# A change to a kernel

A Trainium2 kernel in Tile. Each change is traced through the code before it is run; then its result is given, and at the end why.

## The inputs

From the reference program:

~~~python
D_MODEL = 1024
BATCH = 1
SEQ = 128
DEPTH = 2
DEC_BATCH = 1
DEC_SEQ = 256
PAST_LEN = 128
GRID_W = 64
ATT_HEADS = 8
ATT_KV_HEADS = 2
ATT_GROUP = ATT_HEADS // ATT_KV_HEADS
HEAD_DIM = 64
WINDOW = 128
ATT_BLOCK = 128
ROPE_BASE = 10000.0
GLA_HEADS = 4
GLA_DK = 64
GLA_DV = 128
GLA_RANK = 16
GLA_TAU = 16.0
GLA_CHUNK = 64
POOL_GROUPS = 4
POOL_GROUP_DIM = 128
POOL_WINDOWS = (2, 4, 8, 16)
D_FF = -(-8 * D_MODEL // (3 * 256)) * 256
ATT_Q = ATT_HEADS * HEAD_DIM
ATT_KV = ATT_KV_HEADS * HEAD_DIM
GLA_QK = GLA_HEADS * GLA_DK
GLA_VW = GLA_HEADS * GLA_DV
POOL_W = POOL_GROUPS * POOL_GROUP_DIM
IN_SPLITS = (ATT_Q, ATT_KV, ATT_KV, GLA_QK, GLA_QK, GLA_VW, GLA_VW, GLA_RANK, GLA_RANK, POOL_W, D_MODEL, D_MODEL, D_MODEL)
IN_WIDTH = sum(IN_SPLITS)
EPS = 1e-6
NEG = -1e30
kernel_name = 'hybrid_dit_prefix_ctx_step'
_drawn_inputs = setup_inputs
def setup_inputs(seed: int = 0) -> dict:
    key = jax.random.key(seed)
    ks = jax.random.split(key, 32)
    f32 = jnp.float32
    nrm = lambda k, shape, s: jax.random.normal(k, shape, f32) * s
    gain = lambda k, shape: 1.0 + 0.02 * jax.random.normal(k, shape, f32)
    D = D_MODEL
    return {
        'x_prompt': nrm(ks[0], (BATCH, SEQ, D), 1.0),
        'x_sample': nrm(ks[1], (DEC_BATCH, DEC_SEQ, D), 1.0),
        'c': nrm(ks[2], (DEC_BATCH, D), 1.0),
        'cache_k': nrm(ks[3], (DEC_BATCH, DEPTH, PAST_LEN, ATT_KV_HEADS, HEAD_DIM), 1.0),
        'cache_v': nrm(ks[4], (DEC_BATCH, DEPTH, PAST_LEN, ATT_KV_HEADS, HEAD_DIM), 1.0),
        'state_gla': nrm(ks[5], (DEC_BATCH, DEPTH, 2, GLA_HEADS, GLA_DK, GLA_DV), 1.0),
        'c_ctx': nrm(ks[6], (D,), 1.0),
        'w_in': nrm(ks[7], (DEPTH, D, IN_WIDTH), D ** -0.5),
        'g_qn': gain(ks[8], (DEPTH, HEAD_DIM)),
        'g_kn': gain(ks[9], (DEPTH, HEAD_DIM)),
        'att_sink': nrm(ks[10], (DEPTH, ATT_HEADS), 0.5),
        'w_gate2': nrm(ks[11], (DEPTH, 2, GLA_RANK, GLA_QK), GLA_RANK ** -0.5),
        'b_gate2': nrm(ks[12], (DEPTH, 2, GLA_QK), 0.1),
        'g_gla_out': gain(ks[13], (DEPTH, GLA_DV)),
        'w_pool': nrm(ks[14], (DEPTH, POOL_GROUPS, POOL_GROUP_DIM, POOL_GROUP_DIM), POOL_GROUP_DIM ** -0.5),
        'pool_scale': 1.0 + 0.1 * jax.random.normal(ks[15], (DEPTH, POOL_W), f32),
        'w_br_a': nrm(ks[16], (DEPTH, ATT_Q, D), ATT_Q ** -0.5),
        'w_br_b': nrm(ks[17], (DEPTH, GLA_VW, D), GLA_VW ** -0.5),
        'w_br_c': nrm(ks[18], (DEPTH, POOL_W, D), POOL_W ** -0.5),
        'w_out': nrm(ks[19], (DEPTH, D, D), D ** -0.5),
        'g_norm1': gain(ks[20], (DEPTH, D)),
        'g_norm2': gain(ks[21], (DEPTH, D)),
        'w_mod': nrm(ks[22], (DEPTH, D, 6 * D), D ** -0.5),
        'b_mod': nrm(ks[23], (DEPTH, 6 * D), 0.02),
        'w_ff_gate': nrm(ks[24], (DEPTH, D, D_FF), D ** -0.5),
        'w_ff_up': nrm(ks[25], (DEPTH, D, D_FF), D ** -0.5),
        'w_ff_down': nrm(ks[26], (DEPTH, D_FF, D), D_FF ** -0.5),
    }
def setup_inputs(seed=0):
    import zlib
    import numpy as np
    out = dict(_drawn_inputs(seed))
    spreads = {}
    factors = {'state_gla': 4.734,
     'g_qn': 24.329,
     'att_sink': 64.0,
     'g_gla_out': 7.114,
     'g_norm1': 2.952,
     'g_norm2': 2.8}
    for name, (base, spread) in spreads.items():
        noise = np.random.default_rng([zlib.crc32(name.encode()), seed]).standard_normal(out[name].shape)
        drawn = base * np.exp(spread * noise) if base else spread * noise
        out[name] = __import__('jax').numpy.asarray(drawn.astype(out[name].dtype))
    for name, factor in factors.items():
        out[name] = (out[name] * factor).astype(out[name].dtype)
    return out
~~~

## The kernel

This version passes the check below. Parts that the changes do not touch are left out, as marked.

~~~python
from contextlib import ExitStack
import concourse.bass as bass
import concourse.tile as tile
from concourse import mybir
from concourse._compat import with_exitstack
F32 = mybir.dt.float32
F32R = mybir.dt.float32r
U8 = mybir.dt.uint8
AF = mybir.ActivationFunctionType
ALU = mybir.AluOpType
AX = mybir.AxisListType
D = 1024
KT = D // 128
TC = 128
T = 384
NF = 22
L = 2
EPS = 1e-6
GLA_DV = 128
LEVELS = (128, 64, 32, 16, 8, 4, 2)
SEG = ((0, 128), (128, 384))
# ... lines 22 to 24 left out
class Kern:
# ... lines 26 to 28 left out
        self.sb = pool("sb", 1)
        self.ps = pool("ps", 1, space=bass.MemoryType.PSUM)
# ... lines 31 to 34 left out
        self.raw = {}
# ... lines 36 to 43 left out
        self.fillq = []
        self.accq = []
        self.low = []
# ... lines 47 to 49 left out
        self.modT = {}
        self.modfin = {}
# ... lines 52 to 54 left out
        self.held = []
    def nm(self, s):
        self.nctr += 1
        return f"{s}_{self.nctr}"
    def t(self, tag, shape, dt=F32, bufs=1):
        return self.sb.tile(shape, dt, tag=tag, name=self.nm(tag), bufs=bufs)
    def mid(self, i, shape, dt=F32):
        return self.t(f"m{i}", shape, dt)
    def ev(self):
        return self.t("ev", [128, T], bufs=4)
    def p(self, tag, shape=(128, 512), bufs=1):
        return self.ps.tile(list(shape), F32, tag=tag, name=self.nm(tag), bufs=bufs)
    def pd(self):
        return self.p("d", bufs=3)
    def psa(self, hold=False):
        while self.sa_i % 4 in self.held:
            self.sa_i += 1
        i = self.sa_i % 4
        self.sa_i += 1
        if hold:
            self.held.append(i)
        return self.p(f"s{i}")
# ... lines 77 to 83 left out
    def seg(self, units, fn, ticks=1):
        self.segs.append((units, fn, ticks))
    def run_low(self):
        low, self.low = self.low, []
# ... lines 88 to 137 left out
        for units, fn, ticks in self.segs:
# ... lines 139 to 156 left out
        for _ in range(n):
# ... lines 158 to 164 left out
    def flush(self):
        late, self.late = self.late, []
        self.mark = 0
        for f in late:
            f()
    def join(self, gen):
        self.flush()
        for _ in gen:
            self.flush()
        if gen in self.threads:
            self.threads.remove(gen)
    def mm3(self, ps, u, nk, xs, k0, first, last, col=0, width=128):
# ... lines 177 to 180 left out
        for w, xi in ((h, 0), (h, 1), (l, 0)):
            for k in range(nk):
                nc.tensor.matmul(ps, w[:, k * width + col:k * width + col + 128], xs[xi](k0 + k),
                                 start=first and n == 0, stop=last and n == tot - 1)
                n += 1
# ... lines 186 to 192 stand in the diff
            for ps, u in zip(pss, us):
                h, l = self.wt[u]
                nc.tensor.matmul(ps, h[:, c], xs[0](k), start=k == 0, stop=False)
                nc.tensor.matmul(ps, l[:, c], xs[0](k), start=False, stop=False)
# ... lines 197 to 202 stand in the diff
    def split_out(self, h, l, v):
        self.nc.scalar.activation(h, v, AF.Copy)
        self.late.append(lambda: self.nc.vector.tensor_tensor(l, v, h.bitcast(F32), op=ALU.subtract))
    def head(self):
        nc, a, t = self.nc, self.a, self.t
        ch = self.t("pr", [16, 128], bufs=4)
# ... lines 209 to 219 left out
        self.cst = t("cst", [128, 4])
        for i, v in enumerate((EPS, 1.0, 1.0 / D)):
            nc.vector.memset(self.cst[:, i:i + 1], v)
        self.sc = t("sc", [128, 8, 32])
        nc.vector.memset(self.sc, 0.0)
        self.one = t("one", [128, 128])
        nc.vector.memset(self.one, 1.0)
# ... lines 227 to 230 left out
        for i in (0, 33):
            nc.gpsimd.memset(self.pick[:, i:i + 1], 1.0)
        for i in (0, 34):
# ... lines 234 to 255 stand in the diff
            nc.scalar.activation(junk, self.xraw[c], AF.Square, accum_out=ss[:, c:c + 1])
        for n in range(3):
            self.x_t(n)
        rs = t("rs4", [128, 3])
        self.rsqrt_n(rs, ss, 3, 1.0 / D)
        self.dg0 = self.diag(rs)
    def x_t(self, n):
        nc = self.nc
        ps = self.psa()
# ... lines 265 to 267 left out
    def plan_start(self, rows, row_fn, load_gl):
        nc, a = self.nc, self.a
        st = {}
        w_mod = a["w_mod"][0]
        um, ur = {}, {}
        for n in range(KT + 1):
            if n < KT:
                um[n] = [self.unit(("mod0", n, v), self.w_cols(w_mod, v * D + n * 128), 0,
# ... lines 276 to 300 left out
        def post(n):
            raw = st.pop(n)
            pt = self.psa()
            for v in range(2):
                nc.tensor.transpose(pt[:, v * 128:v * 128 + 128], raw[:, v * 128:v * 128 + 128], self.ident)
            m = self.modT[0]
            ab = m[:, n:n + 9:8, :]
            src = pt[:, 0:256].rearrange("p (v j c) -> p v c j", v=2, j=4)[:, :, 0:2, :]
            nc.vector.tensor_reduce(ab, src, axis=AX.X, op=ALU.add)
            vec = self.vec[0]
            bm = vec[:, V_BMOD + n:V_BMOD + n + 9:8]
            nc.vector.tensor_tensor(ab, ab, bm.unsqueeze(2).to_broadcast([128, 2, 2]), op=ALU.add)
            nc.vector.tensor_scalar(m[:, 8 + n], m[:, 8 + n], 1.0, vec[:, V_N1 + n:V_N1 + n + 1],
                                    op0=ALU.add, op1=ALU.mult)
            self.hn(0, n, 8, 0, self.rs0)()
        self.modfin[0, 0] = self.modfin[0, 1] = iter(())
# ... lines 317 to 349 left out
        for _ in range(8):
# ... lines 351 to 357 left out
        for _ in range(8):
# ... lines 359 to 361 left out
    def prep_vec(self, l, part):
        nc = self.nc
        c0, c1 = ((0, V_N2), (V_N2, NV))[part]
        ps = self.psa()
# ... lines 366 to 373 left out
    def load_vec(self, l):
        nc, a = self.nc, self.a
        rows = lambda x: x.rearrange("(k p) -> k p", p=128)
        v = self.vraw[l, 0] = self.t("pr", [V_N2, 128], bufs=4)
        nc.sync.dma_start(v[V_BMOD:V_BMOD + 48], rows(a["b_mod"][l]))
        nc.sync.dma_start(v[V_N1:V_N1 + 8], rows(a["g_norm1"][l]))
        v = self.vraw[l, 1] = self.t("pr", [NV - V_N2, 128], bufs=4)
        at = lambda i, n=1: v[i - V_N2:i - V_N2 + n]
        q = nc.gpsimd
        q.dma_start(at(V_N2, 8), rows(a["g_norm2"][l]))
        q.dma_start(at(V_PS, 4), rows(a["pool_scale"][l]))
# ... lines 385 to 389 left out
    def mod_vec(self, l, v):
        st = {}
        def step(kt, mid):
# ... lines 393 to 400 stand in the diff
                                     start=kt == 0, stop=kt == KT - 1, tile_position=(0, 32 * j))
                if kt == KT - 1:
                    self.modfin[l, v] = self.spawn(self.mod_fin(l, v, st["ps"]))
            return [self.mod_unit(l, v, kt, mid)], fn, 0
        return [lambda mid, kt=kt: step(kt, mid) for kt in range(KT)]
    def mod_unit(self, l, v, kt, mid=None):
        return self.unit(("mod", l, v, kt), lambda tl: self.nc.sync.dma_start(
            tl, self.a["w_mod"][l][kt * 128:kt * 128 + 128, v * D:v * D + D]), 0, mid)
    def mod_vec_acc(self, l, v):
        st = {}
        def step(kt):
            def fn(u):
                nc = self.nc
                if kt == 0:
                    st["acc"] = [self.t(n, [128, 1024]) for n in ("P", "A")]
                for c, acc in enumerate(st["acc"]):
                    s = self.sc[:, kt, c:c + 1]
                    if kt == 0:
                        nc.vector.tensor_scalar(acc, self.raw[u], s, None, op0=ALU.mult)
                    else:
                        nc.vector.scalar_tensor_tensor(out=acc, in0=self.raw[u], scalar=s, in1=acc,
                                                       op0=ALU.mult, op1=ALU.add)
                if kt == KT - 1:
                    self.modfin[l, v] = self.spawn(fin())
            return [self.mod_unit(l, v, kt)], fn, 0
        def fin():
            yield
            yield
            ps = self.psa()
            for c, acc in enumerate(st["acc"]):
                for j in range(4):
                    self.nc.tensor.matmul(ps[32 * j:32 * j + 32, 0:256], self.pick[:, 32 * c:32 * c + 32],
                                          acc[:, j * 256:j * 256 + 256], start=c == 0, stop=c == 1,
                                          tile_position=(0, 32 * j))
            yield from self.mod_fin(l, v, ps)
        return [lambda kt=kt: step(kt) for kt in range(KT)]
    def filler(self, n=1):
        self.run_later(self.fill_units([None] * n), n)
    def fill_units(self, mids):
        return [self.fillq.pop(0)(m) for m in mids if self.fillq]
    def run_later(self, steps, n):
        for _ in range(min(n, len(steps))):
            self.seg(*steps.pop(0))
    def mod_fin(self, l, v, ps):
# ... lines 445 to 452 stand in the diff
            yield
        pt = self.psa()
        for b in range(2):
            nc.tensor.transpose(pt[:, b * 128:b * 128 + 128], raw[:, b * 128:b * 128 + 128], self.ident)
        m = self.modT[l]
# ... lines 458 to 461 left out
        nc.vector.tensor_tensor(dst, p4[:, :, :, 0:2], bm.unsqueeze(3).to_broadcast([128, 4, 2, 2]), op=ALU.add)
        if v == 1:
            self.scale1(l, 8, V_N1)
        elif v == 4:
            self.scale1(l, 32, V_N2)
        elif v in (2, 5):
            nc.vector.tensor_scalar(m[:, v * 8:v * 8 + 8], m[:, v * 8:v * 8 + 8], 0.5, None, op0=ALU.mult)
    def scale1(self, l, f, vg):
        m = self.modT[l]
        self.nc.vector.scalar_tensor_tensor(
# ... lines 472 to 490 stand in the diff
    def rsqrt_g(self, y, ms, n, scale, shape=lambda v: v):
        nc = self.nc
        r = self.t("rsmall", [128, 2, 48], bufs=1)
        v, t1 = r[:, 0, 0:n], r[:, 1, 0:n]
        nc.scalar.activation(shape(y), ms, AF.Sqrt, bias=self.cst[:, 0:1], scale=scale)
        yield
        nc.vector.tensor_scalar(shape(v), ms, scale, EPS, op0=ALU.mult, op1=ALU.add)
        nc.vector.reciprocal(y, y)
        nc.vector.tensor_tensor(t1, y, y, op=ALU.mult)
        nc.vector.tensor_tensor(t1, t1, v, op=ALU.mult)
        nc.vector.tensor_scalar(t1, t1, -0.5, 1.5, op0=ALU.mult, op1=ALU.add)
# ... lines 502 to 517 stand in the diff
                                     self.ident.unsqueeze(1).to_broadcast([128, 3, 128]),
                                     y.unsqueeze(2).to_broadcast([128, 3, 128]), op=ALU.mult)
        return dg
    def hn(self, l, n, fa, fb, rs):
        nc = self.nc
        m = self.modT[l]
        tmp = self.ev()
        for v, (c0, c1) in enumerate(SEG):
            nc.vector.scalar_tensor_tensor(out=tmp[:, c0:c1], in0=self.x[n][:, c0:c1],
                                           scalar=m[:, fa + n, v:v + 1], in1=rs[:, c0:c1],
                                           op0=ALU.mult, op1=ALU.mult)
        for v, (c0, c1) in enumerate(SEG):
            nc.scalar.activation(self.hh[n][:, c0:c1], tmp[:, c0:c1], AF.Identity, bias=m[:, fb + n, v:v + 1])
# ... lines 531 to 537 stand in the diff
                                               scalar=m[:, fb + n, v:v + 1],
# ... lines 539 to 556 stand in the diff
            nc.vector.scalar_tensor_tensor(out=self.x[n][:, c0:c1], in0=ps[:, c0:c1],
                                           scalar=self.modT[l][:, fg + n, v:v + 1], in1=self.x[n][:, c0:c1],
                                           op0=ALU.mult, op1=ALU.add)
    def gla_gates(self, l, gl, wg):
        nc = self.nc
        P = self.P = self.t("P", [128, 12, 129])
# ... lines 563 to 565 left out
        for q in range(4):
# ... lines 567 to 569 left out
            nc.tensor.matmul(ps, wg[:, q * 128:q * 128 + 128], gl)
            b = self.vec[l][:, V_BG + q:V_BG + q + 1]
            nc.scalar.activation(E[:, q, :], ps, AF.Abs, bias=b)
            nc.vector.tensor_scalar(N[:, q, :], ps, b, 0.0, op0=ALU.add, op1=ALU.min)
            if q % 2:
                nc.scalar.activation(E[:, q - 1:q + 1, :], E[:, q - 1:q + 1, :], AF.Exp, scale=-1.0)
# ... lines 576 to 588 left out
    def gla(self, l, st):
        nc, P = self.nc, self.P
        qk = st["qbkb"]
        qk2 = qk.rearrange("p (s i) t -> p s (i t)", s=2)
        A = self.t("A", [128, 12, 128])
# ... lines 594 to 606 left out
        ps = self.psg()
# ... lines 608 to 613 left out
        def subs(li):
            B = LEVELS[li]
            W = B // 2
# ... lines 617 to 635 left out
        def products(li):
            B = LEVELS[li]
# ... lines 638 to 702 left out
        nc.scalar.activation(Ek, Ek, AF.Exp, scale=1.0 / 16)
# ... lines 704 to 712 left out
        ps = self.psg()
# ... lines 714 to 744 left out
        for i in range(2):
            for c in range(2):
                cs = slice(c * 128, c * 128 + 128)
# ... lines 748 to 752 left out
        nc.scalar.activation(Qi, Qi, AF.Exp, scale=1.0 / 16)
# ... lines 754 to 760 left out
        tmp = self.mid(4, [128, 3, 512])
        rbs = st["rbs"]
        ss = self.t("ss", [128, 12])
        for c in range(3):
            pg = self.psg()
            for h in range(4):
# ... lines 767 to 769 left out
                if c:
                    cs = slice((c - 1) * 128, c * 128)
# ... lines 772 to 783 left out
        rs = self.t("rso", [128, 12])
# ... lines 785 to 794 left out
        for c in range(3):
# ... lines 796 to 798 left out
            cs = slice(c * 128, c * 128 + 128)
# ... lines 800 to 810 left out
        nc.vector.tensor_tensor(dst, src, cs, op=ALU.mult)
# ... lines 812 to 816 left out
        ps = self.psa()
# ... lines 818 to 823 left out
    def attn(self, l, st):
# ... lines 825 to 830 left out
        ps = self.psa()
# ... lines 832 to 840 left out
        ps = self.psa()
# ... lines 842 to 853 left out
        ps = self.psa()
# ... lines 855 to 857 left out
        kn = st["k"]
        nc.vector.tensor_tensor(kn, kn, ps[:, 0:T], op=ALU.mult)
        KA = st["KA"] = self.t("KA", [128, T])
# ... lines 861 to 864 left out
        ps = self.psa()
# ... lines 866 to 882 left out
        def score(u):
            blk, j, v = units[u]
            W = 128 if blk == 0 else 384
            kk = st["k"][:, 0:128] if blk == 0 else st["KA"]
# ... lines 887 to 894 left out
            nm = self.t("nm", [128, 4], bufs=4)
# ... lines 896 to 900 left out
        def expo(u):
            ps, nm, W, r, h = prob[u]
# ... lines 903 to 907 left out
        def scale(u):
            e, nm, W = prob[u]
# ... lines 910 to 912 left out
        def trans(u):
            blk, j, v = units[u]
            nk = 1 if blk == 0 else 3
            e = prob.pop(u)[0]
            if v == 0:
                pTs[u // 2] = self.t("pT", [128, 2, T], bufs=2)
            ps = self.psa()
            for c in range(nk):
                nc.tensor.transpose(ps[:, c * 128:c * 128 + 128], e[:, c * 128:c * 128 + 128], self.ident)
            nc.scalar.activation(pTs[u // 2][:, v, 0:nk * 128], ps[:, 0:nk * 128], AF.Copy)
        def pv(w):
            blk, j, _ = units[2 * w]
            vidx = (0,) if blk == 0 else (1, 2, 3)
            qs = slice(blk * 128, blk * 128 + 128)
            pT = pTs.pop(w)
            ps = self.psa()
            for c in range(len(vidx)):
                for v in range(2):
                    nc.tensor.matmul(ps[64 * v:64 * v + 64, 0:128], vt[:, vidx[c], 64 * v:64 * v + 64],
                                     pT[:, v, c * 128:c * 128 + 128], start=c == 0, stop=c == len(vidx) - 1,
# ... lines 933 to 941 stand in the diff
            if s >= 6 and s % 2 == 0:
                pv((s - 6) // 2)
            if 2 <= s < n + 2:
                scale(s - 2)
# ... lines 946 to 981 left out
    def w_cols(self, w, c0, nk=KT, k0=0, width=128):
# ... lines 983 to 985 left out
    def plan_layer(self, l):
        nc, a = self.nc, self.a
        st = {}
        w_in = a["w_in"][l]
        ucol = lambda key, c0: self.unit((l, key), self.w_cols(w_in, c0))
# ... lines 991 to 993 left out
        def rows(k):
            def dma(tl):
                ks = slice(k * 128, k * 128 + 128)
                nc.sync.dma_start(tl[:, 0:512], w_in[ks, C_QB:C_QB + 512])
            return self.unit((l, "row", k), dma, 512)
        def begin():
            st["misc"] = m = self.mid(7, [128, 1536])
            st["wg"] = wg = m[:, 1024:1536]
            nc.gpsimd.memset(wg, 0.0)
            for g in range(4):
                for d in range(2):
                    r = 32 * g + 16 * d
                    nc.sync.dma_start(wg[r:r + 16, d * 256:d * 256 + 256], a["w_gate2"][l, d])
            st["gl"] = self.t("vf", [128, T])
# ... lines 1008 to 1014 left out
        def row_fn(u, k):
            if k == 0:
                st["z"] = [self.pd() for _ in range(3)] + [
                    self.psa(hold=True), self.psa(hold=True) if l else self.p("m")]
# ... lines 1019 to 1047 stand in the diff
                    self.spawn(self.setup())
                st["gla"] = self.spawn(self.gla_all(l, st))
        if l == 0:
# ... lines 1051 to 1068 stand in the diff
                self.mm3(ps[:, 0:T], u, KT, self.xs, 0, True, True)
                evac(ps[:, 0:T])
            self.seg([ucol(key, c0) if u is None else u], fn)
        self.seg([], begin2, 0)
        for g in range(4):
            def uc_evac(ps, g=g):
                if g == 0:
                    u0 = self.mid(10, [128, 3, 416])
                    u1 = self.mid(11, [128, 3, 416])
                    st["uc"] = [u0[:, 0], u0[:, 1], u0[:, 2], u1[:, 0]]
                    st["pw"] = [u1[:, 1], u1[:, 2]]
                    st["oc"] = (self.mid(4, [128, 4, T], F32R), self.mid(5, [128, 4, T], F32R))
                m = st["uc"][g]
                for c0, c1 in ((0, 8), (136, 152), (408, 416)):
                    nc.gpsimd.memset(m[:, c0:c1], 0.0)
                nc.scalar.activation(m[:, 8:136], ps[:, 0:128], AF.Copy)
                nc.scalar.activation(m[:, 152:408], ps[:, 128:384], AF.Copy)
# ... lines 1086 to 1103 left out
        for j in range(4):
            def q_dma(tl, j=j):
                d3 = tl.rearrange("p (k c) -> p k c", k=KT)
                for v in range(2):
                    c0 = v * 256 + j * 64
                    nc.sync.dma_start(d3[:, :, v * 64:v * 64 + 64],
                                      w_in[:, c0:c0 + 64].rearrange("(k p) c -> p k c", p=128))
            def q_fn(u, j=j):
                ps = self.pd()
                self.mm3(ps[:, 0:T], u, KT, self.xs, 0, True, True)
                sq = self.t("pr", [128, T], bufs=4)
                st.setdefault("qsq", []).append(sq)
                nc.scalar.activation(sq, ps[:, 0:T], AF.Square)
                nc.scalar.activation(st["q"][:, j, :], ps[:, 0:T], AF.Copy,
                                     scale=self.vec[l][:, V_QN:V_QN + 1])
# ... lines 1119 to 1122 left out
        for s in range(4):
            def vb_fn(u, s=s):
                h, lo = self.wt[u]
# ... lines 1126 to 1128 left out
                for z, w in ((0, h), (1, h), (0, lo)):
                    for k in range(2):
                        kk = 2 * s + k
# ... lines 1132 to 1138 left out
                if s == 3:
                    st["vb"] = self.mid(2, [128, 3, 512])
                    for c in range(3):
                        if c == 1:
                            nc.vector.tensor_copy(st["vb"][:, c, :], vps[c])
                        else:
                            nc.scalar.activation(st["vb"][:, c, :], vps[c], AF.Copy)
            self.seg([self.unit((l, "vb", s), self.w_cols(w_in, C_VB, nk=2, k0=2 * s, width=512))], vb_fn)
        for h in range(4):
            def rb_evac(ps, h=h):
                if h == 0:
                    st["rbs"] = self.mid(3, [128, 4, T])
                tt = self.t("tt", [128, T], bufs=2)
                nc.scalar.activation(tt, ps, AF.Tanh, scale=0.5)
                def late():
                    nc.vector.scalar_tensor_tensor(out=st["rbs"][:, (h % 2) * 2 + h // 2, :], in0=tt, scalar=1.0,
                                                   in1=ps, op0=ALU.add, op1=ALU.mult)
# ... lines 1156 to 1163 stand in the diff
                ws = w[:, n2 * 256:n2 * 256 + 256]
                if perm:
                    for v in range(2):
                        nc.sync.dma_start(d3[64 * v:64 * v + 64],
                                          ws[v * 256:v * 256 + 256].rearrange("(j d) c -> d j c", j=4))
                else:
                    nc.sync.dma_start(d3, ws.rearrange("(k p) c -> p k c", p=128))
            return fn
        def branch(name, wname, c_gate, before, xs, perm, finish, last=False):
            for n2 in range(4):
                hold = {}
                def g_fn(u, n2=n2, i=0, hold=hold):
                    ps = self.pd()
                    self.mm3(ps[:, 0:T], u, KT, self.xs, 0, True, True)
                    tt = hold[i] = self.t("tt", [128, T], bufs=2)
                    nc.scalar.activation(tt, ps[:, 0:T], AF.Tanh, scale=0.5)
# ... lines 1180 to 1186 stand in the diff
                    if n2 == 0:
                        before()
                    x2 = xs()
                    h, lo = self.wt[u]
                    ps = [self.pd()[:, 0:T] for i in range(2)]
                    for w, xi in ((h, 0), (h, 1), (lo, 0)):
                        for i in range(2):
                            for k in range(4):
                                nc.tensor.matmul(ps[i], w[:, k * 256 + i * 128:k * 256 + i * 128 + 128], x2[xi](k),
                                                 start=w is h and xi == 0 and k == 0, stop=w is lo and k == 3)
# ... lines 1197 to 1199 left out
                    for i in range(2):
                        finish(2 * n2 + i, hold[i], ps[i])
                    if n2 == 3:
                        st[name + "_done"] = True
                self.seg([ub], b_fn)
        def fin_c(n, tt, ps):
# ... lines 1206 to 1213 left out
        def fin_b(n, tt, ps):
            if n % 4 == 0:
                st.setdefault("mix", {})[n // 4] = (
                    self.mid(4 + n // 4, [128, 4, T], F32R), self.mid(2 + n // 4, [128, 4, T], F32R))
            nc.vector.scalar_tensor_tensor(out=tt, in0=tt, scalar=1.0, in1=ps, op0=ALU.add, op1=ALU.mult)
            nc.vector.tensor_tensor(tt, tt, st["M"][n // 4][:, n % 4, :], op=ALU.add)
            h, lo = st["mix"][n // 4]
            self.split_out(h[:, n % 4, :], lo[:, n % 4, :], tt)
        two = lambda k1, k2=None: (lambda: tuple(
            (lambda k, z=z: st[k1][z][:, k, :]) for z in range(2)))
        def before_c():
            self.join(st["pool"])
        branch("c", "w_br_c", C_GC, before_c, two("oc"), False, fin_c)
        def before_a():
            self.join(st["attn"])
# ... lines 1229 to 1231 left out
        def before_b():
            self.join(st["gla"])
        ob = lambda: tuple((lambda k, z=z: st["ob"][z][:, (k % 2) * 2 + k // 2, :]) for z in range(2))
# ... lines 1235 to 1248 stand in the diff
            out_evac(0, p0[:, 0:T])
            out_evac(1, p1[:, 0:T])
        uo = lambda n: self.unit((l, "wo", n), self.w_cols(a["w_out"][l], n * 128))
        self.seg([uo(0), uo(1)], out_first)
        for n in range(2, KT):
            def o_fn(u, n=n):
                ps = self.pd()
# ... lines 1256 to 1277 stand in the diff
            self.late.append(lambda: nc.vector.scalar_tensor_tensor(
                out=tt, in0=tt, scalar=1.0, in1=pg, op0=ALU.add, op1=ALU.mult))
            return tt
        def act_u(j, tt, pu):
            if j % 4 == 0:
                g = j // 4
                if g < NF // 4:
                    st["u"][g] = (self.mid(2 * g, [128, 4, T], F32R), self.mid(2 * g + 1, [128, 4, T], F32R))
                else:
                    m = self.mid(2 * g, [128, 4, T], F32R)
                    st["u"][g] = (m[:, 0:2], m[:, 2:4])
# ... lines 1289 to 1307 stand in the diff
                    ps = self.pd()
                    self.mm3(ps[:, 0:T], u, KT, self.xs, 0, True, True)
                    hold[0] = act_g(ps[:, 0:T])
                def fu(u, j=j, hold=hold):
                    ps = self.pd()
# ... lines 1313 to 1321 stand in the diff
            for k0, nk in ((0, 8), (8, 7), (15, 7)):
                u = self.unit((l, "fd", n, k0), self.w_cols(a["w_ff_down"][l], n * 128, nk=nk, k0=k0), nk * 128)
                def fn(u, n=n, k0=k0, nk=nk, hold=hold):
                    if k0 == 0:
                        self.flush()
                        hold[0] = self.pd()
# ... lines 1328 to 1335 stand in the diff
                        if final:
                            g_ = self.spawn(self.out_tile(n))
                            if n == KT - 1:
# ... lines 1339 to 1349 stand in the diff
        yield
        y = self.t(f"hh{n}", [128, 3, 128])
        ps = self.psa()
# ... lines 1353 to 1355 left out
        cs = slice(n * 128, n * 128 + 128)
        nc.sync.dma_start(self.o["y_prompt"][0][:, cs], y[:, 0])
        nc.sync.dma_start(self.o["y_sample"][0].rearrange("(c p) d -> p c d", c=2)[:, :, cs], y[:, 1:3])
@with_exitstack
def tile_hybrid_dit_step(ctx: ExitStack, tc: tile.TileContext, a, o):
    k = Kern(ctx, tc, a, o)
# ... lines 1362 to 1374 stand in the diff
        'att_sink', 'w_gate2', 'b_gate2', 'g_gla_out', 'w_pool', 'pool_scale', 'w_br_a', 'w_br_b', 'w_br_c',
        'w_out', 'g_norm1', 'g_norm2', 'w_mod', 'b_mod', 'w_ff_gate', 'w_ff_up', 'w_ff_down']
_OUTS = [('y_prompt', (1, 128, 1024)), ('y_sample', (1, 256, 1024)), ('new_k', (1, 2, 128, 2, 64)),
         ('new_v', (1, 2, 128, 2, 64)), ('new_state_gla', (1, 2, 2, 4, 64, 128))]
def _constants():
# ... lines 1380 to 1393 left out
    for i, B in enumerate((32, 16, 8, 4, 2)):
# ... lines 1395 to 1403 left out
    for g in range(4):
        w = 2 << g
        for c0, n in ((0, 128), (128, 256)):
            tt = np.arange(n)
# ... lines 1408 to 1430 left out
~~~

## The check

Each version is built for the chip and then run in the instruction-level simulator with its race detector on. The run must end, and the outputs must be finite and agree with the reference within bounds. A version can fail by a data race, a semaphore race, a deadlock, NaN or inf, wrong values, a read of memory that it has not written, or a refusal by the build. The simulator fills memory that was never written with NaN and refuses most reads of bytes that still belong to an earlier tile. Tile gives a tile its slot at its first write; tiles of one tag take their slots in the order in which the code first writes them, while other ready work may be reordered; a deadlock over slots is found when the kernel is built.

## Change 1, to the kernel above

~~~diff
--- before.py
+++ after.py
@@ -186,7 +186,7 @@
                 if n == tot // 2:
                     self.tick()
                     self.run_low()
-    def mm_side(self, pss, us, xs):
+    def mm_side(self, pss, us, xs, after=None):
         nc = self.nc
         for k in range(KT):
             c = slice(k * 128, k * 128 + 128)
@@ -197,6 +197,8 @@
             for ps, u in zip(pss, us):
                 h, l = self.wt[u]
                 nc.tensor.matmul(ps, h[:, c], xs[1](k), start=False, stop=k == KT - 1)
+            if after:
+                after(k)
             if k in (3, 7):
                 self.tick()
                 self.run_low()
@@ -234,22 +236,23 @@
             nc.gpsimd.memset(self.one_q[0:64, i:i + 1], 1.0 / 64)
             nc.gpsimd.memset(self.one_q[64:128, i + 1:i + 2], 1.0 / 64)
         self.x = [t(f"x{n}", [128, T]) for n in range(KT)]
-        self.hh = [t(f"hh{n}", [128, T], F32R) for n in range(KT)]
-        self.hl = [t(f"hl{n}", [128, T], F32R) for n in range(KT)]
-        self.xs = (lambda k: self.hh[k], lambda k: self.hl[k])
+        self.hh = [t(f"hh{n}", [128, T + 2], F32R) for n in range(KT)]
+        self.hl = [t(f"hl{n}", [128, T + 2], F32R) for n in range(KT)]
+        self.xs = (lambda k: self.hh[k][:, 0:T], lambda k: self.hl[k][:, 0:T])
+        self.xw = (lambda k: self.hh[k], lambda k: self.hl[k])
         for l in range(L):
             self.modT[l] = t(f"modT{l}", [128, 48, 2])
         ps = self.psa()
         nc.tensor.transpose(ps[:, 0:16], ch, self.ident[0:16, 0:16])
         cT = t("cT", [128, 16])
         nc.vector.tensor_copy(cT, ps[:, 0:16])
-        th = t("cth", [128, 16])
+        th = t("rsmall", [128, 16])
         nc.scalar.activation(th, cT, AF.Tanh, scale=0.5)
         nc.vector.tensor_scalar(cT, cT, 0.5, None, op0=ALU.mult)
         nc.vector.scalar_tensor_tensor(
             out=self.sc[:, :, 0:2], in0=th.rearrange("p (v k) -> p k v", v=2), scalar=1.0,
             in1=cT.rearrange("p (v k) -> p k v", v=2), op0=ALU.add, op1=ALU.mult)
-        ss = t("rs3", [128, 3])
+        ss = t("nm", [128, 3], bufs=4)
         self.load_sqrt()
         for c in range(3):
             junk = self.mid(9, [128, 1024])
@@ -393,8 +396,7 @@
             def fn(u):
                 nc = self.nc
                 if kt == 0:
-                    st["ps"] = self.psa(hold=True) if v == 5 else self.p("m")
-                    st["ps"] = st["ps"][:, 0:256]
+                    st["ps"] = self.p("m")[:, 0:256]
                 for j in range(4):
                     nc.tensor.matmul(st["ps"][32 * j:32 * j + 32], self.sc[:, kt, :],
                                      self.raw[u][:, j * 256:j * 256 + 256],
@@ -445,8 +447,6 @@
         nc = self.nc
         raw = self.t("modraw", [128, 256])
         nc.scalar.activation(raw, ps[:, 0:256], AF.Copy)
-        if v == 5:
-            self.held.clear()
         for _ in range(6):
             yield
         while l not in self.vec:
@@ -472,19 +472,16 @@
             out=m[:, f:f + 8], in0=m[:, f:f + 8], scalar=1.0,
             in1=self.vec[l][:, vg:vg + 8].unsqueeze(2).to_broadcast([128, 8, 2]),
             op0=ALU.add, op1=ALU.mult)
-    def ssq_new(self):
-        return {"acc": self.t("ssq", [128, T])}
     def ssq_add(self, n):
-        nc, s = self.nc, self.ssq
+        nc = self.nc
         if n == 0:
-            nc.scalar.activation(s["acc"], self.x[n], AF.Square)
+            self.ssq = self.t("ssq", [128, T])
+            nc.scalar.activation(self.ssq, self.x[n], AF.Square)
             return
-        sq = self.ev() if n < KT - 1 else self.t("sql", [128, T])
+        sq = self.ev()
         nc.scalar.activation(sq, self.x[n], AF.Square)
-        if n < KT - 1:
-            nc.gpsimd.tensor_tensor(s["acc"], s["acc"], sq, op=ALU.add)
-        else:
-            s["last"] = sq
+        e = nc.gpsimd if n < KT - 1 else nc.vector
+        e.tensor_tensor(self.ssq, self.ssq, sq, op=ALU.add)
     def rsqrt_n(self, y, ms, n, scale):
         for _ in self.rsqrt_g(y, ms, n, scale):
             pass
@@ -502,16 +499,36 @@
         nc.vector.tensor_tensor(y, y, t1, op=ALU.mult)
     def load_sqrt(self):
         self.nc.scalar.activation(self.t("rs4", [128, 3]), self.cst[:, 0:3], AF.Sqrt)
-    def norm_a(self):
-        nc, s = self.nc, self.ssq
-        pm = self.psa()[:, 0:3]
-        for c in range(3):
-            cs = slice(c * 128, c * 128 + 128)
-            nc.tensor.matmul(pm[:, c:c + 1], s["acc"][:, cs], self.cst[:, 2:3], start=True, stop=False)
-            nc.tensor.matmul(pm[:, c:c + 1], s["last"][:, cs], self.cst[:, 2:3], start=False, stop=True)
-        y = self.t("rs3", [128, 3])
-        self.rsqrt_n(y, pm, 3, 1.0)
-        s["dg"] = self.diag(y)
+    def norm(self):
+        nc = self.nc
+        ps = self.psa()[:, 0:T]
+        nc.tensor.matmul(ps, self.one, self.ssq)
+        y = self.t("sql", [128, T])
+        v, t1 = self.ev(), self.ev()
+        nc.scalar.activation(y, ps, AF.Sqrt, bias=self.cst[:, 0:1], scale=1.0 / D)
+        nc.vector.tensor_scalar(v, ps, 1.0 / D, EPS, op0=ALU.mult, op1=ALU.add)
+        nc.vector.reciprocal(y, y)
+        nc.vector.tensor_tensor(t1, y, y, op=ALU.mult)
+        nc.vector.tensor_tensor(t1, t1, v, op=ALU.mult)
+        nc.vector.tensor_scalar(t1, t1, -0.5, 1.5, op0=ALU.mult, op1=ALU.add)
+        nc.vector.tensor_tensor(y, y, t1, op=ALU.mult)
+        return y
+    def pre(self, l, n, fa, fb):
+        nc, m = self.nc, self.modT[l]
+        x, h, lo = self.x[n], self.hh[n], self.hl[n]
+        for v, (c0, c1) in enumerate(SEG):
+            nc.scalar.activation(h[:, c0:c1], x[:, c0:c1], AF.Copy, scale=m[:, fa + n, v:v + 1])
+        nc.scalar.activation(h[:, T:T + 2], m[:, fb + n, :], AF.Copy)
+        for v, (c0, c1) in enumerate(SEG):
+            nc.vector.scalar_tensor_tensor(out=lo[:, c0:c1], in0=x[:, c0:c1], scalar=m[:, fa + n, v:v + 1],
+                                           in1=h[:, c0:c1].bitcast(F32), op0=ALU.mult, op1=ALU.subtract)
+        nc.gpsimd.tensor_tensor(lo[:, T:T + 2], m[:, fb + n, :], h[:, T:T + 2].bitcast(F32), op=ALU.subtract)
+    def post(self, out, ps, rs, bb, scale=1.0):
+        nc = self.nc
+        nc.scalar.activation(bb, ps[:, T:T + 2], AF.Copy, scale=scale)
+        nc.vector.scalar_tensor_tensor(out=out, in0=ps[:, 0:T], scalar=scale, in1=rs, op0=ALU.mult, op1=ALU.mult)
+        for v, (c0, c1) in enumerate(SEG):
+            nc.scalar.activation(out[:, c0:c1], out[:, c0:c1], AF.Identity, bias=bb[:, v:v + 1])
     def diag(self, y):
         dg = self.t("sql", [128, T])
         self.nc.vector.tensor_tensor(dg.rearrange("p (c t) -> p c t", c=3),
@@ -531,7 +548,7 @@
         if n % 2:
             for v, (c0, c1) in enumerate(SEG):
                 nc.scalar.activation(tmp[:, c0:c1], tmp[:, c0:c1], AF.Identity, bias=m[:, fb + n, v:v + 1])
-            nc.gpsimd.tensor_tensor(self.hl[n], tmp, self.hh[n].bitcast(F32), op=ALU.subtract)
+            nc.gpsimd.tensor_tensor(self.hl[n][:, 0:T], tmp, self.hh[n][:, 0:T].bitcast(F32), op=ALU.subtract)
         def low():
             for v, (c0, c1) in enumerate(SEG):
                 nc.vector.scalar_tensor_tensor(out=self.hl[n][:, c0:c1], in0=tmp[:, c0:c1],
@@ -539,18 +556,6 @@
                                                in1=self.hh[n][:, c0:c1].bitcast(F32),
                                                op0=ALU.add, op1=ALU.subtract)
         return lambda: None if n % 2 else low()
-    def norm_b(self, l, fa, fb, now=KT):
-        for v in (fa // 8, fb // 8):
-            self.join(self.modfin[l, v])
-        rs = self.psa(hold=now < KT)[:, 0:T]
-        self.nc.tensor.matmul(rs, self.one, self.ssq["dg"])
-        low = lambda: None
-        for n in range(now):
-            nxt = self.hn(l, n, fa, fb, rs)
-            low()
-            low = nxt
-        low()
-        return rs
     def residual(self, l, n, ps, fg):
         nc = self.nc
         for v, (c0, c1) in enumerate(SEG):
@@ -933,9 +938,10 @@
                                      tile_position=(0, 64 * v))
             self.split_out(oah[:, j, qs], oal[:, j, qs], ps[:, 0:128])
         n = len(units)
+        yield
         for s in range(n + 6):
-            if 3 <= s < n + 3:
-                trans(s - 3)
+            if 4 <= s < n + 4:
+                trans(s - 4)
             if s % 2 and s <= n:
                 expo(s - 1)
                 expo(s)
@@ -1019,29 +1025,44 @@
             if k == KT - 1:
                 st["qbkb"] = self.mid(1, [128, 4, T])
                 st["q"] = self.mid(0, [128, 4, T])
-            if l and k + 3 < KT:
-                self.hn(l, k + 3, 8, 0, st["rs"])()
             h, lo = self.wt[u]
+            W = T + 2 if l else T
             if k % 4 == 3:
                 ps = st["z"][0]
                 for z, x in enumerate((self.hh, self.hl)):
                     for g in range(4):
                         kk = k - 3 + g
-                        nc.tensor.matmul(ps[32 * g:32 * g + 32, 0:T], st["glw"][:, kk, :], x[kk].bitcast(F32),
+                        nc.tensor.matmul(ps[32 * g:32 * g + 32, 0:W], st["glw"][:, kk, :],
+                                         x[kk][:, 0:W].bitcast(F32),
                                          start=kk == g and z == 0, stop=kk > g and z == 1, tile_position=(0, 32 * g))
             if k == KT - 1:
-                nc.scalar.activation(st["gl"], st["z"][0][:, 0:T], AF.Copy)
+                if l:
+                    bb = self.t("rsmall", [128, 5, 2])
+                    self.post(st["gl"], st["z"][0], st["rs"], bb[:, 4])
+                else:
+                    nc.scalar.activation(st["gl"], st["z"][0][:, 0:T], AF.Copy)
             for i, c in enumerate((2, 3, 0, 1)):
-                ps = st["z"][i + 1][:, 0:T]
+                ps = st["z"][i + 1][:, 0:W]
                 cs = slice(c * 128, c * 128 + 128)
-                nc.tensor.matmul(ps, h[:, cs], self.hh[k], start=k == 0, stop=False)
-                nc.tensor.matmul(ps, h[:, cs], self.hl[k], start=False, stop=False)
-                nc.tensor.matmul(ps, lo[:, cs], self.hh[k], start=False, stop=k == KT - 1)
-                if k == KT - 1:
+                nc.tensor.matmul(ps, h[:, cs], self.hh[k][:, 0:W], start=k == 0, stop=False)
+                nc.tensor.matmul(ps, h[:, cs], self.hl[k][:, 0:W], start=False, stop=False)
+                nc.tensor.matmul(ps, lo[:, cs], self.hh[k][:, 0:W], start=False, stop=k == KT - 1)
+                if k == KT - 1 and l == 0:
                     nc.scalar.activation(st["qbkb"][:, c, :], ps, AF.Copy, scale=0.125 if c < 2 else 1.0)
                 if i == 1:
                     self.tick()
                     self.run_low()
+            if l:
+                if k == 0:
+                    st["rs"] = self.norm()
+                if k == 2:
+                    begin()
+                if k >= 3:
+                    for n in ((0, 1, 2, 3) if k == 3 else (k,)):
+                        self.hn(l, n, 8, 0, st["rs"])()
+                if k == KT - 1:
+                    for i, c in enumerate((2, 3, 0, 1)):
+                        self.post(st["qbkb"][:, c, :], st["z"][i + 1], st["rs"], bb[:, c], 0.125 if c < 2 else 1.0)
             if k == KT - 1:
                 self.held.clear()
                 if l == 0:
@@ -1051,18 +1072,9 @@
             self.started_fn = begin
             self.plan_start(rows, row_fn, load_gl)
         else:
-            ur = [rows(k) for k in range(3)]
-            steps = self.ahead + self.fill_units([None] * 5)
             self.seg([], load_gl, 0)
-            self.run_later(steps, 3)
-            self.seg([], self.norm_a, 0)
-            self.run_later(steps, 3)
-            self.seg([], begin, 0)
-            self.seg([], lambda: st.update(rs=self.norm_b(l, 8, 0, 3)), 0)
-            self.run_later(steps, 2)
-            ur += [rows(k) for k in range(3, KT)]
             for k in range(KT):
-                self.seg([ur[k]], lambda u, k=k: row_fn(u, k))
+                self.seg([rows(k)], lambda u, k=k: row_fn(u, k))
         def tile_seg(key, c0, evac, u=None):
             def fn(u):
                 ps = self.pd()
@@ -1156,8 +1168,7 @@
                     st["rb_done"] = h == 3
                 self.late.append(late)
             tile_seg(("rb", h), C_RB + h * 128, rb_evac)
-            if h == 3:
-                self.filler()
+            self.filler()
         def br_dma(w, n2, perm):
             def fn(tl):
                 d3 = tl.rearrange("p (k c) -> p k c", k=4)
@@ -1180,7 +1191,7 @@
                 for i in range(2):
                     self.seg([ucol((name, "g", 2 * n2 + i), c_gate + (2 * n2 + i) * 128)],
                              lambda u, i=i, n2=n2, hold=hold: g_fn(u, n2, i, hold))
-                    if i or l == 0 and name != "b":
+                    if name != "b" or n2 < 2:
                         self.filler()
                 ub = self.unit((l, name, "w", n2), br_dma(a[wname][l], n2, perm))
                 def b_fn(u, n2=n2, hold=hold):
@@ -1235,14 +1246,14 @@
         branch("b", "w_br_b", C_GB, before_b, ob, False, fin_b)
         mix = tuple((lambda k, z=z: st["mix"][k // 4][z][:, k % 4, :]) for z in range(2))
         def out_evac(n, ps):
-            if n == 0:
-                self.ssq = self.ssq_new()
             self.residual(l, n, ps, 16)
             self.ssq_add(n)
+            self.pre(l, n, 32, 24)
             if n == 4:
                 self.load_sqrt()
         def out_first(u0, u1):
-            self.join(self.modfin[l, 2])
+            for v in (2, 4, 3):
+                self.join(self.modfin[l, v])
             self.flush()
             p0, p1 = self.pd(), self.pd()
             self.mm_side((p0[:, 0:T], p1[:, 0:T]), (u0, u1), mix)
@@ -1256,22 +1267,12 @@
                 self.mm3(ps[:, 0:T], u, KT, mix, 0, True, True)
                 out_evac(n, ps[:, 0:T])
             self.seg([uo(n)], o_fn)
-            if n == 5:
-                self.ahead = self.fill_units((0, 1, 6, 7, 8, 9, 10, 11))
     def plan_ffn(self, l, final):
         nc, a = self.nc, self.a
         st = {"u": {}}
         ucol = lambda w, j: self.unit((l, w, j), self.w_cols(a[w][l], j * 128))
-        first_units = [ucol("w_ff_gate", 0), ucol("w_ff_up", 0)]
-        gate1 = ucol("w_ff_gate", 1)
-        steps = self.ahead + self.fill_units([None] * 3)
-        self.run_later(steps, 3)
-        self.seg([], self.norm_a, 1)
-        self.run_later(steps, 5)
-        self.seg([], lambda: self.norm_b(l, 32, 24), 0)
         if not final:
             self.seg([], lambda: self.spawn(self.more_vec(l + 1)), 0)
-        self.run_later(steps, 3)
         def act_g(pg):
             tt = self.t("tt", [128, T], bufs=2)
             nc.scalar.activation(tt, pg, AF.Tanh, scale=0.5)
@@ -1289,19 +1290,43 @@
             nc.vector.tensor_tensor(tt, tt, pu, op=ALU.mult)
             h, lo = st["u"][j // 4]
             self.split_out(h[:, j % 4, :], lo[:, j % 4, :], tt)
+        def first(u, i):
+            ps = st[i] = self.pd()
+            def after(k):
+                if i == 0 and k == 4:
+                    st["rs"] = self.norm()
+                if i == 1:
+                    if k == 3:
+                        bb = self.t("rsmall", [128, 2, 2])
+                        st["bb"] = bb
+                        self.hn(l, 0, 32, 24, st["rs"])()
+                        self.post(self_t[0], st[0], st["rs"], bb[:, 0])
+                        for n in (1, 2, 3):
+                            self.hn(l, n, 32, 24, st["rs"])()
+                    if k > 3:
+                        self.hn(l, k, 32, 24, st["rs"])()
+            if i == 0:
+                self_t = st["t"] = None, None
+            if i == 1:
+                self_t = st["t"] = self.t("kn", [128, T]), self.t("KA", [128, T])
+            self.mm_side((ps[:, 0:T + 2],), (u,), self.xw, after)
+        def second(u0, u1):
+            p = [self.pd()[:, 0:T] for _ in range(2)]
+            self.mm_side(p, (u0, u1), self.xs)
+            self.post(st["t"][1], st[1], st["rs"], st["bb"][:, 1])
+            tt = act_g(st["t"][0])
+            self.flush()
+            act_u(0, tt, st["t"][1])
+            tt = act_g(p[0])
+            self.flush()
+            act_u(1, tt, p[1])
         for j in range(NF):
+            ug, uu = ucol("w_ff_gate", j), ucol("w_ff_up", j)
             if j == 0:
-                ug, uu = first_units
-            else:
-                ug = gate1 if j == 1 else ucol("w_ff_gate", j)
-            if j == 0:
-                def fn(u0, u1, j=j):
-                    p = [self.pd()[:, 0:T] for _ in range(2)]
-                    self.mm_side(p, (u0, u1), self.xs)
-                    tt = act_g(p[0])
-                    self.flush()
-                    act_u(j, tt, p[1])
-                self.seg([ug, uu], fn)
+                self.seg([ug], lambda u: first(u, 0))
+                self.seg([uu], lambda u: first(u, 1))
+            elif j == 1:
+                self.seg([ug, uu], second)
             else:
                 hold = {}
                 def fg(u, hold=hold):
@@ -1313,9 +1338,9 @@
                     self.mm3(ps[:, 0:T], u, KT, self.xs, 0, True, True)
                     act_u(j, hold[0], ps[:, 0:T])
                 self.seg([ug], fg)
-                self.seg([ucol("w_ff_up", j)], fu)
-            if not final and j and self.accq:
-                self.seg(*self.accq.pop(0)())
+                self.seg([uu], fu)
+            if j > 1:
+                self.acc_step()
         us = tuple((lambda k, z=z: st["u"][k // 4][z][:, k % 4, :]) for z in range(2))
         for n in range(KT):
             hold = {}
@@ -1328,8 +1353,6 @@
                     ps = hold[0][:, 0:T]
                     self.mm3(ps, u, nk, us, k0, k0 == 0, k0 == 15)
                     if k0 == 15:
-                        if not final and n == 0:
-                            self.ssq = self.ssq_new()
                         if n == 0:
                             self.join(self.modfin[l, 5])
                         self.residual(l, n, ps, 40)
@@ -1339,11 +1362,22 @@
                                 self.join(g_)
                         else:
                             self.ssq_add(n)
+                            st.setdefault("pre", []).append(n)
                             if n == 5:
                                 self.load_sqrt()
+                    if not final and n >= 2 and st["pre"]:
+                        if not st.get("joined"):
+                            st["joined"] = True
+                            for v in range(2):
+                                self.join(self.modfin[l + 1, v])
+                        self.pre(l + 1, st["pre"].pop(0), 8, 0)
                 self.seg([u], fn)
-            if not final and n == 5:
-                self.ahead = self.fill_units((11, "P", "A"))
+                if n == 0:
+                    self.acc_step()
+                    self.acc_step()
+    def acc_step(self):
+        if self.accq:
+            self.seg(*self.accq.pop(0)())
     def out_tile(self, n):
         nc = self.nc
         yield
@@ -1362,13 +1396,16 @@
     k.RAWB, k.HB = 4, 3
     with tc.manual_schedule():
         for l in range(L):
-            for v in range(2, 6):
+            for v in (2, 4, 3):
                 k.fillq += k.mod_vec(l, v)
-            for v in range(2 if l else 0):
-                k.accq += k.mod_vec_acc(l, v)
+        for l, v in ((0, 5), (1, 1), (1, 0), (1, 5)):
+            k.accq += k.mod_vec_acc(l, v)
         for l in range(L):
             k.plan_layer(l)
+            if l + 1 == L:
+                assert not k.fillq
             k.plan_ffn(l, l + 1 == L)
+        assert not k.accq
         k.head()
         k.run()
 _INS = ['x_prompt', 'x_sample', 'c', 'cache_k', 'cache_v', 'state_gla', 'c_ctx', 'w_in', 'g_qn', 'g_kn',
~~~

### Trace

1. The diff, hunk by hunk.
 - `mm_side` gains a callback `after(k)`.
 - `hh` and `hl` grow to T+2 = 386 columns; `xw` is the wide view. `th` moves to tag `rsmall`, `ss` to tag `nm`.
 - `mod_vec` always takes PSUM tag `m`; the v == 5 hold and its clear in `mod_fin` go.
 - `ssq_new`, `norm_a` and `norm_b` go. `norm` (tags `sql`, `ev`), `pre` and `post` come.
 - Attention yields once more and delays `trans` by one.
 - `row_fn` for l = 1 runs on unnormalised `hh`, with W = 386, then `post` and `hn`.
 - Fillers are respread, and `out_evac` calls `pre`.
 - `plan_ffn` gets `first`, `second` and `acc_step` (tags `kn`, `KA`, `rsmall`, `P`, `A`).
 - `fillq` now holds v = 2, 4, 3 for both layers; `accq` holds (0,5), (1,1), (1,0), (1,5).

2. Width and operands. A PSUM row of 386 fp32 is 1544 bytes, inside a 2048-byte bank. Copies from `ps[:, T:T+2]` run on ScalarE, and the GpSimd subtractions in `pre` and `hn` have SBUF operands only. `post` reads PSUM once per VectorE instruction, with `rs` in SBUF from `norm`. These are legal.

3. Who writes columns 384 and 385? `pre` writes `h[:, T:T+2]` and `lo[:, T:T+2]` before the layer-1 rows and before `first`. For layer 1, `st["pre"]` holds [0, 1] when n = 2 starts. Pops at k0 = 0 and 8 take 0 and 1, and at k0 = 15 tile 2 is appended and popped. The same goes on to 7, so all eight tiles are written. No NaN source appears there.

4. Small tags. `th` in `rsmall` has its last read before `rsqrt_n` writes its own `rsmall`. In `first`, `bb` is written at k = 3 and last read in `second`; layer-1 rows write their own `bb` at k = 7 and read it in the same call. PSUM tag `d` has three slots: st[0], st[1], then p[0] in the third and p[1] in st[0]'s slot. St[0]'s last reader, `post` at k = 3 of i = 1, is issued before p[1] is written. That closes.

5. Closure `self_t`: each call of `first` binds its own before `mm_side` runs, and only the i == 1 call reads it. Closed.

6. The filler count. Each layer puts 3 * 8 = 24 steps in `fillq`. The printed calls in a layer are 4 for `rb`, 8 for branch c, 8 for branch a and 4 for branch b (n2 = 0, 1): 24. That agrees with `assert not k.fillq` if no left-out line calls it. Layer-0 vectors 2, 4 and 3 are spawned before `out_first` joins them.

7. The accumulator count. `accq` has 4 * 8 = 32 steps: indices 0..7 for (0,5), 8..15 for (1,1), 16..23 for (1,0), 24..31 for (1,5). In `plan_ffn(0)`, `if j > 1: self.acc_step()` runs for j = 2..21, which is 20 steps, indices 0..19. The two calls under `if n == 0:` stand at the indentation of `self.seg([u], fn)`, inside the loop over three k0 values. That is 6 more, indices 20..25. Index 23 follows k0 = 8, so (1,0) is complete before `pre` joins it at n = 2. Indices 24 and 25 follow k0 = 15.

8. What do indices 24 and 25 do? Index 24 is kt = 0 of (1,5). It runs `st["acc"] = [self.t(n, [128, 1024]) for n in ("P", "A")]` and writes both tiles with `tensor_scalar`. Index 25 is kt = 1. The remaining six, kt = 2..7, stay in `accq`. No printed line of `plan_layer(1)` takes from `accq`; the next takers are j = 2..7 of `plan_ffn(1)`. Those steps read and write the same `acc` tiles, and `fin` then reads them by matmul.

9. Who else uses these tags in between? Layer 1's `gla_gates` does `P = self.P = self.t("P", [128, 12, 129])` and `gla` does `A = self.t("A", [128, 12, 128])`. `t` has bufs=1 by default, so there is one slot per tag. The first write of gla's `P` needs the slot of the (1,5) accumulator, whose last accesses are issued in `plan_ffn(1)`. Can those accesses run ahead? Under `tc.manual_schedule()` each engine issues its instructions in the order written, so on VectorE kt = 2..7 stand behind layer 1's work, including VectorE work that reads `P`. `fin`'s matmuls also stand behind layer 1's matmuls. The gla result is required: `before_b` joins `st["gla"]` before branch b, and the FFN follows. The cycle is: gla's `P` waits for the accumulator's release, the release waits for kt = 7 and `fin`, and these wait behind the gla work.

10. Was this possible before? Before, `accq` was filled only for l = 1 with v = 0, 1: 16 steps, and j = 1..21 of the layer-0 FFN gave 21 places. Each accumulator closed inside that FFN. The new fourth vector makes one straddle a layer, so the cycle is new.

11. The layer-1 row loop, at the gate product. At k % 4 == 3 it reads `x[kk][:, 0:W]` for kk = k-3..k. At k = 3 the four tiles are still unnormalised, and `hn` follows the matmuls. At k = 4, 5, 6 the branch `(0, 1, 2, 3) if k == 3 else (k,)` normalises `hh[4]`, `hh[5]` and `hh[6]`. At k = 7 the gate product reads kk = 4, 5, 6, 7, of which three already carry `rs` and the shift. `post` then multiplies the total by `rs` again and adds the bias columns. So `gl` is finite but wrong, should the kernel ever run. The q/k matmuls read tile k before its `hn`, so they are right.

12. Other places. `norm` at k == 0 takes a free `psa` bank beside two held ones. `begin` at k == 2 takes m7 after the layer-0 FFN reads have been issued. Removing the v == 5 hold goes with removing its clear, and (·,5) no longer uses `mod_vec`.

13. Weighing. The (1,5) accumulator holds the only `P` and `A` slots across layer 1, where gla must take them before the FFN can release them. That holds on every schedule and the build finds it. The doubly normalised gate inputs of step 11 would give wrong values, but only in a kernel that got built. The forecast is a slot deadlock, with wrong values second.

Verdict before the run: it deadlocks (chance of passing: 3 in 100).

### Result

The version deadlocked.

~~~text
DeadlockException: Deadlock detected!
Tile P_1139_7178 (needed by I-7262, InstMemset from kernel.py::582) is waiting for a slot of tag 'P' of pool 'sb' (bufs=1); all of that tag's slots are held by P_1006_6198.
Tile raw_1159_7297 (needed by I-7298, InstDMACopy from kernel.py::1121) is waiting for a slot of tag 'raw' of pool 'sb' (bufs=4); all of that tag's slots are held by raw_1128_7096, raw_1132_7121, raw_1140_7179, raw_1144_7189.
If the tiles on a line above must be live at the same time, raise bufs= for their tag or give some of them another tag.
  line 1464, in kernel: with _tile.TileContext(nc) as tc:
~~~

## Trying a fix

Steps 7 to 9 found it: `P_1006_6198` is the (1,5) accumulator holding tag 'P', and `P_1139_7178` is gla's tile. `raw_1159_7297` queues behind. A repair must stop layer 0 after 24 steps, at k0 = 8. Step 11's early `hn` calls need mending too.

~~~diff
--- before.py
+++ after.py
@@ -1058,6 +1058,6 @@
                 if k == 2:
                     begin()
-                if k >= 3:
-                    for n in ((0, 1, 2, 3) if k == 3 else (k,)):
+                if k % 4 == 3:
+                    for n in range(k - 3, k + 1):
                         self.hn(l, n, 8, 0, st["rs"])()
                 if k == KT - 1:
@@ -1373,5 +1373,5 @@
                         self.pre(l + 1, st["pre"].pop(0), 8, 0)
                 self.seg([u], fn)
-                if n == 0:
+                if n == 0 and k0 < 15:
                     self.acc_step()
                     self.acc_step()
~~~

Layer 0 now takes 20 + 4 = 24 steps, so (1,5) starts at j = 2 of the last FFN, after gla, and ends at j = 9, before its join. Each group of four tiles stays raw until its gate product has read it. At k = 7 four `hn` calls take four `ev` tiles, as k = 3 already does. A fault in left-out slot use, or in the numerics of the deferred norm, could still show. Chance of passing: 77 in 100.

The patched version passed the check.

The pass confirms that the two hunks together clear the deadlock and leave right values; each was not tested alone, and the version was not run on a chip. It is a cure: (1,5) now opens after gla. Stopping at 24 steps was not the only repair of the slot order: by the same rule (1,5) may also be closed before gla, with all 32 steps inside the layer-0 FFN; that was not tried. It gives up the layer-0 steps at k0 = 15 and the normalising of tiles 4 to 6 row by row. Filling `accq` with (1,5) only after `plan_layer(1)` would be another place to mend.

## Why change 1 failed

Tiles that share a one-slot tag must follow one another: the later tile's first write waits for the earlier tile's last access. That rule comes from `bufs=1` in `t` and the message's wait. Before the change `accq` held 16 steps against 21 places, so each accumulator closed inside the layer-0 FFN.

The second rule is that a tile must stay unnormalised until every product that `post` will scale has read it. Before the change no product needed this, since the tiles were normalised first and no `post` followed.

On a chip. The build stops while the instructions are being ordered, so no program exists and nothing reaches a chip.

The trace in hindsight. Steps 7 to 9 decided the result and hold. The message confirms tag `P`; it does not name `A`, so what steps 9 and 13 say of that tag is not shown by the run. Step 6 rested on left-out lines; the build got past `assert not k.fillq`, so no filler step is left over. The second fault, step 11, holds by the code but was never run without its repair; the patched version lacks it, because tiles 4 to 7 are now normalised only after the gate product at k = 7.

To carry over. When work is queued in steps that share a one-slot tag with another phase, count the places that drain the queue before that phase and check that no tile of the tag is left open there with its last access behind that phase's own use of the tag.
